# A change to a kernel

A Trainium2 kernel in raw Bass. Each change is traced through the code before it is run; then its result is given, and at the end why.

## The inputs

From the reference program:

~~~python
D_MODEL = 1024
BATCH = 1
SEQ = 1024
DEPTH = 1
DEC_BATCH = 8
DEC_SEQ = 4
PAST_LEN = 1024
PAGE_SIZE = 128
A_HEADS = 8
A_HD = 64
A_QK = 2 * A_HD
A_DV = 2 * A_HD
ROPE_THETA = 10000.0
Q_BLOCK = 128
B_HEADS = 8
B_DK = 128
B_DV = 128
CONV_W = 4
DN_CHUNK = 64
D_FF = 2816
NORM_EPS = 1e-6
A_Q_WIDTH = A_HEADS * A_QK
A_V_WIDTH = A_HEADS * A_DV
B_K_WIDTH = B_HEADS * B_DK
B_V_WIDTH = B_HEADS * B_DV
CONV_CH = 2 * B_K_WIDTH + B_V_WIDTH
IN_SPLITS = (A_Q_WIDTH, A_Q_WIDTH, A_V_WIDTH, CONV_CH, B_V_WIDTH, B_HEADS, B_HEADS, D_MODEL, D_MODEL)
D_IN = sum(IN_SPLITS)
kernel_name = "hybrid_diffattn_gdn_macaron_step"
~~~

The reference program's inputs, by name, type and shape:

~~~text
x_prompt: float32 [1, 1024, 1024]
x_sample: float32 [8, 4, 1024]
cache_k: float32 [1, 80, 128, 8, 128]
cache_v: float32 [1, 80, 128, 8, 128]
state_conv: float32 [1, 8, 3, 3072]
state_delta: float32 [1, 8, 8, 128, 128]
page_table: int32 [8, 8]
ffn1_pre_norm: float32 [1, 1024]
ffn1_w_in: float32 [1, 1024, 5632]
ffn1_w_out: float32 [1, 2816, 1024]
ffn1_post_norm: float32 [1, 1024]
mix_pre_norm: float32 [1, 1024]
w_in: float32 [1, 1024, 9232]
conv_w: float32 [1, 4, 3072]
lambda_q1: float32 [1, 64]
lambda_k1: float32 [1, 64]
lambda_q2: float32 [1, 64]
lambda_k2: float32 [1, 64]
attn_subln: float32 [1, 128]
a_log: float32 [1, 8]
dt_bias: float32 [1, 8]
delta_norm: float32 [1, 128]
w_a_out: float32 [1, 1024, 1024]
w_b_out: float32 [1, 1024, 1024]
w_o: float32 [1, 1024, 1024]
mix_post_norm: float32 [1, 1024]
ffn2_pre_norm: float32 [1, 1024]
ffn2_w_in: float32 [1, 1024, 5632]
ffn2_w_out: float32 [1, 2816, 1024]
ffn2_post_norm: float32 [1, 1024]
~~~

## The kernel

This version passes the check below. Parts that the changes do not touch are left out, as marked.

~~~python
from contextlib import ExitStack
import numpy as np
import concourse.bass as bass
from concourse import mybir
ALU = mybir.AluOpType
ACT = mybir.ActivationFunctionType
F32 = mybir.dt.float32
F32R = mybir.dt.float32r
I32 = mybir.dt.int32
AX = mybir.AxisListType
P = 128
D = 1024
KT = D // P
# ... lines 14 to 18 left out
CH = T // 3
FF = 2816
FT = FF // P
BLK = FT // 2
H = 8
HD = 64
# ... lines 25 to 36 left out
C_ID = 0
C_TRI = C_ID + P
# ... lines 39 to 79 left out
    half = HD // 2
# ... lines 81 to 91 left out
def wait(eng, s, value):
    if not (isinstance(value, int) and value <= 0):
        eng.wait_ge(s, value)
def semaphores(nc, ctx, prefix, taken_over=()):
# ... lines 96 to 133 left out
        after = {6: (3, 4, 5, 6, 7), 3: (5, 6), 0: ()}[extra]
# ... lines 135 to 158 left out
        sem = semaphores(nc, ctx, "at_")
# ... lines 160 to 173 left out
        subln_done, out_hi = sem("subln"), sem("out_hi")
# ... lines 175 to 673 left out
        sem = semaphores(nc, ctx, "sa_", m.keys_in + m.vals_in + [m.last_gate, m.gates_in])
# ... lines 675 to 690 left out
        unit_raw = kb[:, 1, :, :].rearrange("p t w -> p (t w)")[:, 0:2 * D].rearrange("p (u n) -> p u n", u=2)
# ... lines 692 to 702 left out
        half = slice(P // 2, P // 2 + GW)
# ... lines 704 to 984 left out
GW = 32 + H
def delta_heads(nc, m, w_in, w_next, pre_dram, gc_dram, oa_hi_dram, oa_lo_dram, oa_dram, o_dram, state, conv_prompt, conv_sample, delta_prompt, delta_sample):
    with ExitStack() as ctx:
        sem = semaphores(nc, ctx, "dl_", [m.pre_stored])
# ... lines 989 to 1005 left out
        cut_done, put_done, u_zero = (sem(n) for n in ("cut", "put", "u_zero"))
# ... lines 1007 to 1066 left out
        flat = sqs[:, :, :, :].rearrange("p t k d -> p (t k d)")
# ... lines 1068 to 1071 left out
        flat = kp[:, 0:2, :].rearrange("p t d -> p (t d)")
        g_t, b_t, g_tmp = (flat[:, i * NT * H:(i + 1) * NT * H].rearrange("p (t h) -> p t h", h=H) for i in range(3))
        g_seq = kd[0:NS, 0, 0:H * NB].rearrange("p (h b) -> p h b", b=NB)
        flat = kd[:, :, :].rearrange("p t d -> p (t d)")
# ... lines 1076 to 2028 left out
def ffn_units(nc, m, sem, w_in, w_out, d_hid, first_hi, first_lo, x, t_val, t_hi, t_lo, pair_mem, hid_hi, hid_lo, gb, rstd, pre, spans, acc, staged, quads=None):
    e = Memory()
    s_buf, ex_hi, ex_lo, raw_odd, tmp = pair_mem
    silu, hid = gb[:, 0, :], gb[:, 1, :]
    e.raw_full = [sem("raw_full0"), sem("raw_full1")]
    e.pair_full = [sem("pair_full0"), sem("pair_full1")]
    e.hi_done, e.lo_done, e.up_mm, e.s_made = (sem(n) for n in ("w_hi", "w_lo", "up_mm", "s_made"))
    e.gate_done, e.up_done, e.silu_done, e.h_done = (sem(n) for n in ("gate", "up", "silu", "h"))
    e.h_out = [sem("h_out0"), sem("h_out1")]
# ... lines 2038 to 2040 left out
    e.out_full = [sem(f"out_full{k}") for k in range(8)]
    e.out_hi, e.out_lo, e.out_mm = (sem(n) for n in ("out_hi", "out_lo", "out_mm"))
    e.hid_full = [sem(f"hid_full{k}") for k in range(4)]
    e.hid_hi, e.hid_lo = sem("hid_hi"), sem("hid_lo")
    e.y_squared, e.y_copied, e.y_pooled, e.y_summed, e.y_logged, e.y_rooted = (
        sem(n) for n in ("y_squared", "y_copied", "y_pooled", "y_summed", "y_logged", "y_rooted"))
# ... lines 2047 to 2054 stand in the diff
    wout = w_out.rearrange("o (t p) n -> p (o t) n", p=P)
    HALF = KT // 2
    N1 = 7 * (FT - 2)
# ... lines 2058 to 2061 left out
    flat = gb.rearrange("p a t -> p (a t)")
    def halves(a):
        return slice(a * HT, (a + 1) * HT)
# ... lines 2065 to 2189 left out
    def unit_slot(u, low_part):
        return (m.w_lo if low_part else m.w_hi)[:, u % 4 // 2, u % 2 * 512:u % 2 * 512 + 512]
    def unit_raw(u):
        k = u % 8
        return m.w_raw[:, k // 2, k % 2 * 512:k % 2 * 512 + 512] if k < 4 else s_buf[:, k - 4, :]
# ... lines 2195 to 2224 left out
        lo, hi = spans[c]
# ... lines 2226 to 2235 left out
        lo, hi = spans[c]
# ... lines 2237 to 2242 left out
    def hid_low(dve, n):
        c, k = divmod(n, FT)
        lo, hi = spans[c]
        dve.wait_ge(e.hid_hi, n + 1)
        nc.vector.tensor_tensor(hid_lo[:, k, 0:hi - lo], staged(c, n % 4)[:, 0:hi - lo], hid_hi[:, k, 0:hi - lo].bitcast(F32),
                                ALU.subtract).then_inc(e.hid_lo, 1)
# ... lines 2249 to 2280 stand in the diff
    def load_raw(sp, r):
        v, n = RAWS[r]
# ... lines 2283 to 2285 left out
        elif r < 8:
            sp.wait_ge(e.lo_done, 4 + N1)
        elif RAWS[r - 8][1] == 1:
            sp.wait_ge(e.w_sum, SUM_OF[RAWS[r - 8][0]])
        else:
# ... lines 2291 to 2296 stand in the diff
            half, k = divmod(v - NQ, FT)
# ... lines 2298 to 2365 stand in the diff
            act.wait_ge(e.out_mm, KH * (p - 1))
        nc.scalar.copy(x_slot(hid_hi, p, g), x_value(p, g)).then_inc(e.hid_hi, 1)
# ... lines 2368 to 2384 stand in the diff
        else:
            raw_there(act, RAW_OF[v])
        if v < 4:
# ... lines 2388 to 2403 stand in the diff
    def rest_high(act, n):
        act.wait_ge(e.hid_full[n % 4], 16 * (n // 4 + 1))
        act.wait_ge(e.out_mm, KH * 6 if n < 14 else KH * 7)
        nc.scalar.copy(rest_tile(hid_hi, n), staged(2, n % 4)[:, 0:WL]).then_inc(e.rest_hi, 1)
    def rest_low(pool, n):
        pool.wait_ge(e.rest_hi, n + 1)
        nc.gpsimd.tensor_tensor(rest_tile(hid_lo, n), staged(2, n % 4)[:, 0:WL], rest_tile(hid_hi, n).bitcast(F32), ALU.subtract).then_inc(e.rest_lo, 1)
    def pass_bank(p, half):
        b = 4 * (p % 2) + 2 * half
        return m.ps[:, b:b + 2, 0:W3]
    def block_of(i, j, half):
        return acc[j][:, HALF * i + 2 * half:HALF * i + 2 * half + 2, :]
    def read_act(act, q):
        if q in (0, 1, 2):
            act.wait_ge(e.out_mm, KH * (q + 1))
        if q == 0:
            act.wait_ge(e.up_sum, 2 * (FT - 2))
# ... lines 2421 to 2439 stand in the diff
            wait(dve, e.read_dve, READ_DVE[q - 1])
        if q == 1:
            if not second:
# ... lines 2443 to 2457 stand in the diff
            add_block(q, 1, 1)
# ... lines 2459 to 2468 stand in the diff
                load_pair(sp, t + 2)
# ... lines 2470 to 2481 stand in the diff
        def raws(v):
            nonlocal r
            while r < len(RAWS) and RAWS[r][0] <= v:
                load_raw(sp, r)
                r += 1
        for v in range(NQ):
# ... lines 2488 to 2503 stand in the diff
            elif p == 6 and k >= 3:
# ... lines 2505 to 2512 left out
    def quad_scalar(act, during):
        for v in range(NQ):
# ... lines 2515 to 2526 stand in the diff
                elif p == 1 and k in (2, 5, 7, 9):
                    x_high(act, 1 if k == 2 else 2, {2: 2, 5: 0, 7: 1, 9: 2}[k])
                elif k in (2, 4, 6) and 1 < p < 6:
                    x_high(act, p + 1, k // 2 - 1)
# ... lines 2531 to 2546 left out
    def quad_vector(dve, during):
# ... lines 2548 to 2581 stand in the diff
                v = NQ + h * FT + k
                if v + 3 < NQ + 2 * FT:
# ... lines 2584 to 2589 left out
                during(7 + h, k)
# ... lines 2591 to 2610 stand in the diff
            rest_low(pool, n)
        sum_pool(pool, 1, 6, 8)
        for n in range(13, FT):
            rest_low(pool, n)
# ... lines 2615 to 2710 left out
    def scalar(act, t_free, during):
# ... lines 2712 to 2717 left out
        for t in range(2, FT):
# ... lines 2719 to 2726 left out
            for i in range(7):
                if s + 6 + i < N1:
                    pair_high(act, s + 6 + i)
# ... lines 2730 to 2737 stand in the diff
                if i in (4, 6):
                    a = (i - 4) // 2
                    act.wait_ge(e.gate_done, 6 + 2 * (t - 2) + a + 1)
                    nc.scalar.activation(silu[:, halves(a)], silu[:, halves(a)], ACT.Silu).then_inc(e.silu_done, 1)
# ... lines 2742 to 2762 left out
    def classic_gate(dve, t, scale_in):
        for c in range(3):
# ... lines 2765 to 2770 left out
            scaled(silu, c, c).then_inc(e.gate_done, 1)
    def classic_up(dve, t):
        for c in range(3):
            if t == 0:
                dve.wait_ge(e.up_mm, 2 * c + 2)
            else:
                dve.wait_ge(e.up_mm, 9 + c + 1)
# ... lines 2778 to 2783 stand in the diff
            nc.vector.tensor_tensor(hid[:, cols(c)], hid[:, cols(c)], silu[:, cols(c)], ALU.mult).then_inc(e.h_done, 1)
# ... lines 2785 to 2791 stand in the diff
        classic_gate(dve, 0, scale_in)
# ... lines 2793 to 2803 left out
        for t in range(2, FT):
# ... lines 2805 to 2808 left out
            def next_low(i):
                if s + 6 + i < N1:
                    pair_low(dve, s + 6 + i)
# ... lines 2812 to 2823 stand in the diff
            next_low(0)
            if t > 2:
                pair_h(dve, t - 1, 1)
            dve.wait_ge(e.up_mm, 12 + s + 2)
# ... lines 2828 to 2841 left out
            dve.wait_ge(e.up_mm, 12 + s + 5)
            dve.wait_ge(e.h_done, 6 + 2 * (t - 3) + 1 if t > 2 else 6)
            nc.vector.tensor_tensor(g[0], a, two(rstd[:, halves(0)]), ALU.mult).then_inc(e.gate_done, 1)
            dve.wait_ge(e.up_sum, 2 * (t - 2) + 1)
            nc.vector.tensor_tensor(hid[:, halves(1)], hid[:, halves(1)], rstd[:, halves(1)], ALU.mult).then_inc(e.up_done, 1)
# ... lines 2847 to 2852 stand in the diff
            nc.vector.tensor_tensor(hid[:, halves(0)], hid[:, halves(0)], rstd[:, halves(0)], ALU.mult).then_inc(e.up_done, 1)
            dve.wait_ge(e.up_mm, 12 + s + 7)
            dve.wait_ge(e.h_done, 6 + 2 * (t - 2) if t > 2 else 6)
# ... lines 2856 to 2858 left out
            nc.vector.tensor_tensor(silu[:, halves(1)], silu[:, halves(1)], rstd[:, halves(1)], ALU.mult).then_inc(e.gate_done, 1)
# ... lines 2860 to 2880 left out
    def gpsimd(pool, x_dead, during=None):
        t_differences(pool)
        x_dead()
        for t in range(2, FT):
# ... lines 2885 to 2896 left out
            pool.wait_ge(e.s_made, n + 2)
# ... lines 2898 to 2904 stand in the diff
        first = t == 2
# ... lines 2906 to 2908 left out
        if i == 0:
            if first:
                pe.wait_ge(e.gate_done, 5)
# ... lines 2912 to 2957 left out
        lo, hi = spans[c]
# ... lines 2959 to 3008 left out
        lo, hi = spans[c]
# ... lines 3010 to 3013 left out
        lo, hi = spans[c]
        return flat[:, 0:hi - lo]
    def ring(c, o):
        lo, hi = spans[c]
        k = 1 + (o - 1) % 4
        return flat[:, k * WIDE:k * WIDE + hi - lo]
    def square(act, j):
        c, o = divmod(j, KT)
# ... lines 3022 to 3028 stand in the diff
        elif quads:
            act.wait_ge(e.out_mm, NQ + 24 * (o // 4) + tail(4 + o // 4) + o % 4 + 1)
# ... lines 3031 to 3046 left out
    def sum_pool(pool, c, first=1, end=None):
        for o in range(first, end or (8 if c < 2 else 4)):
            pool.wait_ge(e.y_squared, KT * c + o + 1)
            if o > 1:
                pool.wait_ge(e.y_pooled, 7 * c + o - 1)
            nc.gpsimd.tensor_tensor(total(c), total(c), ring(c, o), ALU.add).then_inc(e.y_pooled, 1)
    def sum_y(pe, c, bank):
        lo, hi = spans[c]
# ... lines 3055 to 3068 left out
        lo, hi = spans[c]
# ... lines 3070 to 3083 left out
    e.sum_pool, e.sum_y, e.root_y, e.norm = sum_pool, sum_y, root_y, norm
    e.total, e.ring, e.last_gain, e.square, e.part_count, e.READ_DVE = total, ring, None, square, part_count, READ_DVE
    e.sync, e.scalar, e.vector, e.gpsimd, e.tensor = sync, scalar, vector, gpsimd, tensor
    return e
def tokens_ffn(nc, m, keep, x_prompt, x_sample, gains, subln, dnorm, lams, a_log, dt_bias, state_conv, conv_w, w_in, w_out, d_resid, d_x, d_hid, w_next):
    with ExitStack() as ctx:
        sem = semaphores(nc, ctx, "f1_")
        place = lambda to, n, s, d=F32: to.enter_context(nc.sbuf_tensor("f1_" + n, s, d))
# ... lines 3092 to 3097 left out
        x_hi, x_lo, squared, halved, summed, logged, rooted = (
# ... lines 3099 to 3109 left out
        with ExitStack() as early:
            place(early, "s_again", [P, 4, 512])
            acc, res, u_ring = place(early, "acc", [P, KT, CH]), place(early, "res", [P, KT, CH]), place(early, "u_ring", [P, 2, CH])
# ... lines 3113 to 3132 left out
        flat = gb[:, :, :].rearrange("p a t -> p (a t)")
# ... lines 3134 to 3189 left out
            def during(h, k):
                if h == 1 and k == 6:
                    res_load(0)
                elif h in (2, 4) and k == 17:
                    res_spill(h // 2 - 1)
                elif h in (3, 5) and k == 16:
                    res_load((h - 1) // 2)
                elif h == 4 and k == 4:
                    sp.wait_ge(e.hid_lo, 3 * FT)
                    sp.wait_ge(alog_in, 32)
                    for n in range(3):
                        sp.dma_start(next_raw(n), w_next.rearrange("o (f p) n -> p (o f) n", p=P)[:, :, n * D:n * D + P]).then_inc(next_in[n], 16)
# ... lines 3202 to 3277 left out
            def during(h, k):
                c = h // 2 - 1
                if h in (2, 4):
                    if k == 6:
                        e.root_y(act, c, 4)
                    elif k == 14:
                        h_square(c)
                    elif k == 20:
                        h_root(c)
                elif h in (3, 5):
                    if 2 <= k < 2 + KT:
                        high_u(c, k - 2)
                    if h == 5 and k in (12, 14):
                        high_next((k - 12) // 2)
# ... lines 3292 to 3381 left out
            def during(h, k):
                c = h // 2 - 1
                if h in (2, 4):
                    if 8 <= k < 12:
                        e.norm(dve, c, 2 * (k - 8), POST)
                        e.norm(dve, c, 2 * (k - 8) + 1, POST)
                    elif k in (12, 13):
                        resid(c, k - 12)
                elif h in (3, 5):
                    if k == 1:
                        scale_u(c, 0)
                        scale_u(c, 1)
                    elif 2 <= k < 2 + KT:
                        low_u(c, k - 2)
                        if k < KT:
                            scale_u(c, k)
                    if h == 5 and k in (13, 15):
                        low_next((k - 13) // 2)
# ... lines 3400 to 3436 left out
        def _(pe):
# ... lines 3438 to 3513 left out
            def during(h, k):
                if h in (2, 4):
                    if k == 5:
                        e.sum_y(pe, h // 2 - 1, 4)
                    elif k == 18:
                        sum_h(h // 2 - 1)
# ... lines 3520 to 3534 left out
            pe.wait_ge(e.y_logged, 3)
# ... lines 3536 to 3542 stand in the diff
        raw_full, gate_in = [sem("raw_in0"), sem("raw_in1")], [sem("gate_in0"), sem("gate_in1")]
# ... lines 3544 to 3547 left out
        squared, pooled, summed, logged, rooted = (sem(n) for n in ("squared", "pooled", "summed", "logged", "rooted"))
        normed, added, x_hi, x_lo = (sem(n) for n in ("normed", "added", "x_hi", "x_lo"))
# ... lines 3550 to 3557 left out
        SPANS = [(0, 3 * P), (3 * P, 6 * P), (6 * P, T)]
# ... lines 3559 to 3568 left out
        with ExitStack() as early:
            hid_hi, hid_lo = place(early, "hid_hi", [P, FT, 3 * P], F32R), place(early, "hid_lo", [P, FT, 3 * P], F32R)
        t_hi, t_lo = place(ctx, "t_hi", [P, 4, HALF, T // 2], F32R), place(ctx, "t_lo", [P, 4, HALF, T // 2], F32R)
        gb = place(ctx, "gb", [P, 2, T])
        pair_mem, acc = m.pair_mem, [m.acc_chunk[:, c, :, :] for c in range(2)]
# ... lines 3574 to 3579 left out
        def staged_hid(c, k):
            return m.plain[:, 0, k, 0:3 * P] if c == 0 else m.plain[:, 0, k, T - 3 * P:T]
# ... lines 3582 to 3588 stand in the diff
        ident = m.cst[:, C_ID:C_ID + P]
        lows = m.plain[:, 1, :, :].rearrange("p f t -> p (f t)")
# ... lines 3591 to 3614 left out
        def _(sp):
# ... lines 3616 to 3622 left out
            def load(n):
                src = (w_a, w_b, w_o)[n // KT].rearrange("o (f p) n -> p (o f) n", p=P)
# ... lines 3625 to 3679 left out
            def during(h, k):
                if h == 5 and k == 0:
                    res_load(0)
                elif h == 6 and k == 0:
                    sp.wait_ge(e.hid_lo, e.part_count(6, 2))
                    sp.dma_start(res_last, d_resid[:, :, 6 * P:T]).then_inc(res_in_last, 16)
                elif h == 7 and k == 0:
                    res_load(1)
                elif h == 7 and k in (2, 3, 4):
                    store_row(k - 2)
                elif h == 8 and k in (0, 1, 2):
                    store_row(3 + k)
# ... lines 3692 to 3808 left out
            def during(h, k):
                if h == 3 and k in (7, 8, 9, 10):
                    e.square(act, k - 7)
                elif h == 5 and k in (1, 2):
                    e.square(act, 2 + 2 * k)
                    e.square(act, 3 + 2 * k)
                elif h == 5 and k == 7:
                    e.root_y(act, 0, 3)
                elif h == 6 and k in (5, 6):
                    e.square(act, 2 * k - 2)
                    e.square(act, 2 * k - 1)
                elif h == 6 and k in (7, 8, 9):
                    row(k - 7)
                elif h == 7 and k in (1, 2):
                    e.square(act, 10 + 2 * k)
                    e.square(act, 11 + 2 * k)
                elif h == 7 and k in (8, 10, 12):
                    res_row((k - 8) // 2)
                elif h == 7 and k == 9:
                    e.root_y(act, 1, 0)
                elif h == 7 and k in (18, 19, 21):
                    row({18: 3, 19: 4, 21: 5}[k])
# ... lines 3831 to 3933 left out
            def during(h, k):
                pairs = {(5, 9): (0, 0), (5, 10): (0, 1), (6, 1): (0, 2), (6, 3): (0, 3), (7, 10): (1, 0), (7, 11): (1, 1), (7, 12): (1, 2), (7, 13): (1, 3)}
                sums_of = {(6, 4): (0, 0), (6, 5): (0, 1), (7, 14): (1, 0), (7, 15): (1, 1)}
                if (h, k) in pairs:
                    c, f = pairs[h, k]
                    e.norm(dve, c, 2 * f, 5 * KT)
                    e.norm(dve, c, 2 * f + 1, 5 * KT)
                elif (h, k) in sums_of:
                    resid(*sums_of[h, k])
# ... lines 3943 to 3958 left out
        def _(pool):
# ... lines 3960 to 3970 left out
                nc.gpsimd.tensor_tensor(sums[:, cols(c)], sums[:, cols(c)], sq_even[:, cols(c)], ALU.add).then_inc(pooled, 1)
# ... lines 3972 to 3982 stand in the diff
        def _(pe):
# ... lines 3984 to 4085 left out
            def token_sums(o):
                pe.wait_ge(e.y_squared, 2 * KT + o + 1)
                src = e.ring(2, o) if o else e.total(2)
# ... lines 4089 to 4093 left out
            def during(h, k):
                if h == 5 and k == 6:
                    pe.wait_ge(e.read_dve, e.READ_DVE[4])
                    e.sum_y(pe, 0, 3)
                if h == 6 and k in (7, 8, 9):
                    turn(k - 7)
                if h == 7 and k in (7, 9, 11):
                    turn_residual((k - 7) // 2)
                if h == 7 and k == 8:
                    e.sum_y(pe, 1, 0)
                if h == 7 and k in (17, 18, 20):
                    turn({17: 3, 18: 4, 20: 5}[k])
                if h == 8 and k == 10:
                    pe.wait_ge(e.y_copied, HALF)
                    for t in range(3):
                        for f in range(HALF):
                            mm = turn_last(t, f)
                        mm.then_inc(turned_last, 1)
                if h == 8 and k == 12:
                    pe.wait_ge(e.y_pooled, 17)
                    token_sums(0)
# ... lines 4115 to 4129 left out
def program(nc, io):
    with ExitStack() as ctx:
# ... lines 4132 to 4134 left out
        m.d_const, m.d_rope = io["c_const"], io["c_rope"]
# ... lines 4136 to 4141 stand in the diff
        d_oa_lo = nc.dram_tensor("d_oa_lo", (H, P, T), F32, kind="Internal").ap()
        d_gc = nc.dram_tensor("d_gc", (H, T), F32, kind="Internal").ap()
        d_pre = nc.dram_tensor("d_pre", (GW, T), F32, kind="Internal").ap()
        d_ob = nc.dram_tensor("d_ob", (H, P, T), F32, kind="Internal").ap()
        m.cst = sb("cst", [P, NCONST])
# ... lines 4147 to 4153 left out
            m.plain = sb("plain", [P, 2, KT, T], to=early)
# ... lines 4155 to 4203 left out
        with ExitStack() as early:
            sb("pair_s_again", [P, 4, 512], to=early)
# ... lines 4206 to 4212 stand in the diff
        "lambda_q1", "lambda_k1", "lambda_q2", "lambda_k2", "attn_subln", "a_log", "dt_bias", "delta_norm",
        "w_a_out", "w_b_out", "w_o", "mix_post_norm", "ffn2_pre_norm", "ffn2_w_in", "ffn2_w_out", "ffn2_post_norm"]
_OUTS = [("y_prompt", (1, LP, D)), ("y_sample", (NB, LS, D)),
# ... lines 4216 to 4219 left out
def kernel(**inputs):
# ... lines 4221 to 4223 left out
    arrays, io = {}, {}
    named = {n: np.ascontiguousarray(inputs[n]) for n in _INS}
    named["c_const"], named["c_rope"] = shape_constants()
    for name, a in named.items():
        arrays[f"in_{name}_dram"] = a
        io[name] = nc.dram_tensor(f"in_{name}_dram", a.shape, mybir.dt.from_np(a.dtype), kind="ExternalInput").ap()
    for name, shape in _OUTS:
        io[name] = nc.dram_tensor(f"out_{name}_dram", shape, F32, kind="ExternalOutput").ap()
# ... lines 4232 to 4234 left out
~~~

## The check

Each version is built for the chip and then run in the instruction-level simulator with its race detector on. The run must end, and the outputs must be finite and agree with the reference within bounds. A version can fail by a data race, a semaphore race, a deadlock, NaN or inf, wrong values, a read of memory that it has not written, or a refusal by the build. The simulator fills memory that was never written with NaN and refuses most reads of bytes that still belong to an earlier tile.

## Change 1, to the kernel above

~~~diff
--- before.py
+++ after.py
@@ -2047,8 +2047,11 @@
     e.y_normed, e.h_resid = sem("y_normed"), sem("h_resid")
     if quads:
         e.first_in = [sem(f"first_in{g}") for g in range(3)]
-        e.quad_in = [[sem(f"quad_in{a}{b}") for b in range(2)] for a in range(2)]
-        e.w_sum, e.x_sum, e.x_sum_pool = (sem(n) for n in ("w_sum", "x_sum", "x_sum_pool"))
+        e.quad_in = {p: sem(f"quad_in{p}") for p in (1, 2, 4, 5, 6)}
+        e.w_sum, e.x_sum, e.x_out = (sem(n) for n in ("w_sum", "x_sum", "x_out"))
+        e.w_copied, e.w_added = [sem("w_copied0"), sem("w_copied1")], sem("w_added")
+        e.added = {p: sem(f"x_added{p}") for p in (0, 4, 5, 6)}
+        d_w, d_first, d_sum = quads
         e.rest_hi, e.rest_lo = sem("rest_hi"), sem("rest_lo")
         e.read_act, e.read_dve = sem("read_act"), sem("read_dve")
     win = w_in.rearrange("o (f p) n -> p (o f) n", p=P)
@@ -2249,32 +2252,24 @@
     KH = FT // 2
     W3 = 3 * P
     WL = T - 2 * W3
-    GROUPS = ((0, 4), (4, 7), (7, KH))
-    SOURCES = (((1, 1),), ((0, 1), (1, 1)), ((0, 0), (1, 0)), ((0, 0), (1, 1)), ((1, 0), (1, 1)), ((0, 0),), ((0, 1), (0, 0)))
-    MINUS = (4, 6)
+    GROUPS = ((0, 4), (4, 8), (8, KH))
+    SOURCES = (((1, 1),), None, None, None, ((1, 0), (1, 1)), ((0, 0),), ((0, 1), (0, 0)))
+    PAIRED = {1: ((0, 1), (1, 1)), 2: ((0, 0), (1, 0)), 3: ((0, 0), (1, 1))}
     NQ = 7 * KH
-    RAWS = [(KH * p + k, n) for p in range(7) for k in range(KH) for n in range(len(SOURCES[p]))] + [(v, 0) for v in range(NQ, NQ + 2 * FT)]
+    RAWS = [(KH * p + k, n) for p in range(7) for k in range(KH) for n in range(len(SOURCES[p] or (0,)))] + [(v, 0) for v in range(NQ, NQ + 2 * FT)]
     RAW_OF = {v: r for r, (v, n) in enumerate(RAWS) if n == 0}
     SUM_OF = {v: i + 1 for i, v in enumerate(v for v, n in RAWS if n == 1)}
-    X_SUM = {pg: i + 1 for i, pg in enumerate([(0, 0), (0, 1), (0, 2)] + [(p, g) for p in (3, 4, 5, 6) for g in (0, 2)])}
-    X_SUM_POOL = {3: 1, 4: 2, 5: 3, 6: 4}
+    COPIES = [(p, k) for p in PAIRED for k in range(KH)]
     READ_ACT = (4, 6, 8, 8, 8, 8, 8)
     READ_DVE = (0, 2, 4, 8, 10, 14, 16)
     plain = [m.plain[:, a, HALF * b:HALF * (b + 1), :].rearrange("p f t -> p (f t)").rearrange("p (k n) -> p k n", n=W3) for a in range(2) for b in range(2)]
-    B11, B12, B21, B22 = plain[3], plain[2], plain[0], plain[1]
-    scratch = {0: flat[:, 0:4 * W3].rearrange("p (k n) -> p k n", n=W3), 1: m.cst[:, C_TRI:C_TRI + 3 * W3].rearrange("p (k n) -> p k n", n=W3),
-               2: flat[:, 0:4 * W3].rearrange("p (k n) -> p k n", n=W3)}
+    HOME = {1: plain[3], 2: plain[0], 3: plain[3], 4: plain[2], 5: plain[1], 6: plain[3]}
+    FIRST = (m.plain[:, 0, 0:4, 0:W3], m.plain[:, 1, 0:4, 0:W3], plain[1][:, 0:KH - 8, :])
     def part_count(p, g):
         return 3 * p + g + 1
-    def first_part(a, g):
-        return m.plain[:, a, 0:GROUPS[g][1] - GROUPS[g][0], 0:W3]
     def x_value(p, g):
         lo, hi = GROUPS[g]
-        if p == 0:
-            return first_part(0, g)
-        if p == 3:
-            return scratch[g]
-        return {1: B11, 2: B22, 4: B21, 5: B22, 6: B12}[p][:, lo:hi, :]
+        return FIRST[g] if p == 0 else HOME[p][:, lo:hi, :]
     def x_slot(buf, p, g):
         lo, hi = GROUPS[g]
         return buf[:, KH * (p % 2) + lo:KH * (p % 2) + hi, :]
@@ -2291,6 +2286,11 @@
             sp.wait_ge(e.out_lo, RAWS[r - 8][0] + 1)
         if v < NQ:
             p, k = divmod(v, KH)
+            if p in PAIRED:
+                if k == 0:
+                    sp.wait_ge(e.w_added, 16 * len(COPIES))
+                sp.dma_start(unit_raw(r), d_w[p - 1, k]).then_inc(e.out_full[r % 8], 16)
+                return
             a, half = SOURCES[p][n]
             k += KH * a
         else:
@@ -2298,68 +2298,82 @@
         sp.dma_start(unit_raw(r), wout[:, k, half * 512:half * 512 + 512]).then_inc(e.out_full[r % 8], 16)
     def raw_there(eng, r):
         eng.wait_ge(e.out_full[r % 8], 16 * (r // 8 + 1))
+    def copy_pairs(sp, t):
+        for p, k in COPIES[2 * (t - 2):2 * (t - 1)]:
+            a, half = PAIRED[p][0]
+            sp.dma_start(d_w[p - 1, k], wout[:, k + KH * a, half * 512:half * 512 + 512]).then_inc(e.w_copied[t % 2], 16)
+    def add_pairs(pool, t):
+        if 2 * (t - 2) < len(COPIES):
+            pool.wait_ge(e.w_copied[t % 2], 16 * (2 * ((t - 2) // 2) + len(COPIES[2 * (t - 2):2 * (t - 1)])))
+        for p, k in COPIES[2 * (t - 2):2 * (t - 1)]:
+            a, half = PAIRED[p][1]
+            pool.dma_start(d_w[p - 1, k], wout[:, k + KH * a, half * 512:half * 512 + 512], accum_op=ALU.add).then_inc(e.w_added, 16)
+    def hid_part(s, b):
+        return d_hid[s, :, W3 * b:W3 * b + W3]
+    def store_sums(sp, t):
+        for d in (d_first, d_sum):
+            sp.dma_start(d[t], hid[:, 0:W3]).then_inc(e.x_out, 16)
+    def add_stored(pool, s):
+        j = s - KH
+        if s < KH:
+            for a in range(2):
+                pool.wait_ge(e.h_out[a], 16 * (s + 1))
+            pool.wait_ge(e.x_out, 32 * (s + 1))
+            wait(pool, e.added[6], 16 * s)
+            pool.dma_start(d_sum[s], hid_part(s, 1), accum_op=ALU.add).then_inc(e.added[6], 16)
+            return
+        pool.wait_ge(e.h_out[0], 16 * (s + 1))
+        if j == 0:
+            pool.wait_ge(e.x_out, 32 * KH)
+            pool.wait_ge(e.added[6], 16 * KH)
+        wait(pool, e.added[0], 16 * j)
+        pool.dma_start(d_first[j], hid_part(s, 0), accum_op=ALU.add).then_inc(e.added[0], 16)
+        pool.wait_ge(e.h_out[1], 16 * (s + 1))
+        pool.dma_start(hid_part(j, 1), hid_part(s, 1), accum_op=ALU.add).then_inc(e.added[5], 16)
+    def add_lower(pool, s):
+        pool.wait_ge(e.added[0], 16 * (s - KH + 1))
+        pool.dma_start(hid_part(s, 0), hid_part(s, 1), accum_op=ALU.add).then_inc(e.added[4], 16)
     def load_first_parts(sp, g):
         lo, hi = GROUPS[g]
-        if g == 0:
+        if g < 2:
             sp.wait_ge(e.up_mm, 12 + N1 - 6)
         else:
-            sp.wait_ge(e.hid_lo, part_count(0, g - 1))
-        sp.wait_ge(e.h_out[0], 16 * (KH + hi))
-        for a in range(2):
-            sp.dma_start(first_part(a, g), d_hid[KH * (1 - a) + lo:KH * (1 - a) + hi, :, 0:W3].rearrange("k p n -> p k n")).then_inc(e.first_in[g], 16)
-    def load_quad(sp, a, b, k):
+            sp.wait_ge(e.up_mm, 12 + N1)
+        sp.wait_ge(e.added[0], 16 * hi)
+        sp.dma_start(FIRST[g], d_first[lo:hi].rearrange("k p n -> p k n")).then_inc(e.first_in[g], 16)
+    def load_quad(sp, p, k):
         if k == 0:
-            if (a, b) in ((0, 0), (1, 1)):
+            if p == 1:
                 sp.wait_ge(e.up_mm, 12 + N1)
+            elif p == 6:
+                sp.wait_ge(e.hid_lo, part_count(3, 2))
             else:
-                sp.wait_ge(e.hid_lo, part_count(0, 2))
-            if (a, b) == (1, 1):
+                sp.wait_ge(e.up_mm, 12 + N1)
+                sp.wait_ge(e.hid_lo, part_count(0, {2: 0, 4: 1, 5: 2}[p]))
+            if p in e.added:
+                sp.wait_ge(e.added[p], 16 * KH)
+            elif p == 2:
                 for s in range(2):
                     sp.wait_ge(e.h_out[s], 16 * FT)
-        sp.dma_start(((B11, B12), (B21, B22))[a][b][:, k, :], d_hid[KH * a + k, :, W3 * b:W3 * b + W3]).then_inc(e.quad_in[a][b], 16)
-    def quad_there(eng, a, b):
-        eng.wait_ge(e.quad_in[a][b], 16 * KH)
-    def x_sum(eng, engine, p, g, done):
+        src = {1: (k, 0), 2: (KH + k, 1), 4: (KH + k, 0), 5: (k, 1)}
+        sp.dma_start(HOME[p][:, k, :], d_sum[k] if p == 6 else hid_part(*src[p])).then_inc(e.quad_in[p], 16)
+    def quad_there(eng, p):
+        eng.wait_ge(e.quad_in[p], 16 * KH)
+    def x_sum(dve, g):
         lo, hi = GROUPS[g]
         part = slice(lo, hi)
+        quad_there(dve, 2)
+        dve.wait_ge(e.hid_lo, part_count(1, g))
+        nc.vector.tensor_tensor(HOME[3][:, part, :], HOME[1][:, part, :], HOME[2][:, part, :], ALU.subtract).then_inc(e.x_sum, 1)
+    def x_high(act, p, g):
         if p == 0:
-            eng.wait_ge(e.first_in[g], 32)
-            x, y, op = first_part(0, g), first_part(1, g), ALU.subtract
+            act.wait_ge(e.first_in[g], 16)
         elif p == 3:
-            quad_there(eng, 0, 0)
-            quad_there(eng, 1, 1)
-            if g == 1:
-                eng.wait_ge(e.gate_done, 6 + 2 * (FT - 2))
-                eng.wait_ge(e.up_done, 6 + 2 * (FT - 2))
-            elif g == 0:
-                for s in range(2):
-                    eng.wait_ge(e.h_out[s], 16 * FT)
-            else:
-                eng.wait_ge(e.hid_lo, part_count(3, 0))
-            x, y, op = B11[:, part, :], B22[:, part, :], ALU.add
-        elif p == 4:
-            quad_there(eng, 1, 0)
-            quad_there(eng, 1, 1)
-            x, y, op = B21[:, part, :], B22[:, part, :], ALU.add
-        elif p == 5:
-            quad_there(eng, 0, 1)
-            eng.wait_ge(e.hid_lo, part_count(2, 2))
-            x, y, op = B12[:, part, :], B22[:, part, :], ALU.subtract
+            act.wait_ge(e.x_sum, g + 1)
         else:
-            eng.wait_ge(e.x_sum, X_SUM[5, 2])
-            eng.wait_ge(e.x_sum_pool, X_SUM_POOL[5])
-            x, y, op = B11[:, part, :], B12[:, part, :], ALU.add
-        engine.tensor_tensor(x_value(p, g), x, y, op).then_inc(done, 1)
-    def x_high(act, p, g):
+            quad_there(act, p)
         if p == 1:
-            quad_there(act, 0, 0)
             act.wait_ge(e.up_mm, 12 + N1)
-        elif p == 2:
-            quad_there(act, 1, 1)
-        elif p and g == 1:
-            act.wait_ge(e.x_sum_pool, X_SUM_POOL[p])
-        else:
-            act.wait_ge(e.x_sum, X_SUM[p, g])
         if p == 0:
             act.wait_ge(e.up_mm, 12 + N1 - 7 + (2, 3, 4, 6)[(GROUPS[g][1] * W3 - 1) // (HALF * HT)])
         elif p >= 2:
@@ -2368,17 +2382,18 @@
     def x_low(dve, p, g):
         dve.wait_ge(e.hid_hi, part_count(p, g))
         nc.vector.tensor_tensor(x_slot(hid_lo, p, g), x_value(p, g), x_slot(hid_hi, p, g).bitcast(F32), ALU.subtract).then_inc(e.hid_lo, 1)
-    def w_sum(pool, v):
+    def w_sum(dve, v):
         r = RAW_OF[v]
-        raw_there(pool, r)
-        raw_there(pool, r + 1)
-        op = ALU.subtract if v // KH in MINUS else ALU.add
-        nc.gpsimd.tensor_tensor(unit_raw(r), unit_raw(r), unit_raw(r + 1), op).then_inc(e.w_sum, 1)
+        raw_there(dve, r)
+        raw_there(dve, r + 1)
+        nc.vector.tensor_tensor(unit_raw(r), unit_raw(r), unit_raw(r + 1), ALU.subtract).then_inc(e.w_sum, 1)
     def used(v):
         if v < NQ:
             return v + 1
         h, k = divmod(v - NQ, FT)
         return NQ + 24 * h + (k + 1 if k < tail(4 + h) else tail(4 + h) + 4)
+    def lower_rest(v):
+        return v >= NQ and (v - NQ) % FT >= KH
     def w_high(act, v):
         if v in SUM_OF:
             act.wait_ge(e.w_sum, SUM_OF[v])
@@ -2388,16 +2403,23 @@
             act.wait_ge(e.up_mm, 12 + N1 - 10 + v + 1)
         else:
             act.wait_ge(e.out_mm, used(v - 4))
-        nc.scalar.copy(unit_slot(v, False), unit_raw(RAW_OF[v])).then_inc(e.out_hi, 1)
+        if lower_rest(v):
+            nc.scalar.mul(unit_slot(v, False), unit_raw(RAW_OF[v]), -1.0).then_inc(e.out_hi, 1)
+        else:
+            nc.scalar.copy(unit_slot(v, False), unit_raw(RAW_OF[v])).then_inc(e.out_hi, 1)
     def w_low(dve, v):
         dve.wait_ge(e.out_hi, v + 1)
+        if lower_rest(v):
+            nc.vector.scalar_tensor_tensor(out=unit_slot(v, True), in0=unit_raw(RAW_OF[v]), scalar=-1.0, in1=unit_slot(v, False).bitcast(F32),
+                                           op0=ALU.mult, op1=ALU.subtract).then_inc(e.out_lo, 1)
+            return
         nc.vector.tensor_tensor(unit_slot(v, True), unit_raw(RAW_OF[v]), unit_slot(v, False).bitcast(F32), ALU.subtract).then_inc(e.out_lo, 1)
     def rest_tile(buf, n):
         at = KH * W3 + n * WL if n < 14 else (n - 14) * WL
         return buf.rearrange("p k n -> p (k n)")[:, at:at + WL]
     def load_rest(sp, n):
         if n < 4:
-            sp.wait_ge(e.hid_lo, part_count(4, 2))
+            sp.wait_ge(e.hid_lo, part_count(3, 2))
         else:
             sp.wait_ge(e.rest_lo, n - 3)
         sp.dma_start(staged(2, n % 4)[:, 0:WL], d_hid[n, :, 2 * W3:T]).then_inc(e.hid_full[n % 4], 16)
@@ -2421,19 +2443,22 @@
             act.wait_ge(e.gate_sum, FT - 2)
             for i in (1, 0):
                 for half in range(2):
-                    nc.scalar.copy(block_of(i, 0, half), pass_bank(q, half)).then_inc(e.read_act, 1)
+                    nc.scalar.mul(block_of(i, 0, half), pass_bank(q, half), -1.0).then_inc(e.read_act, 1)
         elif q == 1:
             for half in range(2):
                 nc.scalar.mul(block_of(1, 1, half), pass_bank(q, half), -1.0).then_inc(e.read_act, 1)
         elif q == 2:
             for half in range(2):
-                nc.scalar.copy(block_of(0, 1, half), pass_bank(q, half)).then_inc(e.read_act, 1)
-    def add_block(q, i, j):
+                nc.scalar.mul(block_of(0, 1, half), pass_bank(q, half), -1.0).then_inc(e.read_act, 1)
+    def add_block(q, i, j, sign=1.0):
         for half in range(2):
             y = block_of(i, j, half)
-            if q == 1:
-                nc.vector.wait_ge(e.read_act, READ_ACT[0] + half + 1)
-            nc.vector.tensor_tensor(y, pass_bank(q, half), y, ALU.add).then_inc(e.read_dve, 1)
+            if q in (1, 2):
+                nc.vector.wait_ge(e.read_act, READ_ACT[q - 1] + half + 1)
+            if sign > 0:
+                nc.vector.tensor_tensor(y, pass_bank(q, half), y, ALU.add).then_inc(e.read_dve, 1)
+            else:
+                nc.vector.scalar_tensor_tensor(out=y, in0=pass_bank(q, half), scalar=-1.0, in1=y, op0=ALU.mult, op1=ALU.add).then_inc(e.read_dve, 1)
     def read_dve(dve, q, second):
         if not second:
             dve.wait_ge(e.out_mm, KH * (q + 1))
@@ -2443,15 +2468,12 @@
                 add_block(q, 1, 0)
         elif q == 2:
             if not second:
-                for half in range(2):
-                    y = block_of(0, 0, half)
-                    dve.wait_ge(e.read_act, READ_ACT[1] + half + 1)
-                    nc.vector.scalar_tensor_tensor(out=y, in0=pass_bank(q, half), scalar=-1.0, in1=y, op0=ALU.mult, op1=ALU.add).then_inc(e.read_dve, 1)
+                add_block(q, 0, 0)
         elif q == 3:
             add_block(q, *((1, 1) if second else (0, 0)))
         elif q == 4:
             if not second:
-                add_block(q, 0, 0)
+                add_block(q, 0, 0, -1.0)
         elif q == 5:
             add_block(q, *((1, 1) if second else (0, 1)))
         elif not second:
@@ -2459,10 +2481,12 @@
     def quad_sync(sp, before_odd, during):
         load_pair(sp, 2)
         store_h(sp, 0, 0)
+        store_sums(sp, 0)
         store_h(sp, 0, 1)
         before_odd()
         load_pair(sp, 3)
         store_h(sp, 1, 0)
+        store_sums(sp, 1)
         store_h(sp, 1, 1)
         for t in range(2, FT - 1):
             if t + 2 < FT:
@@ -2470,12 +2494,15 @@
             else:
                 for r in range(4):
                     load_raw(sp, r)
+            copy_pairs(sp, t)
             store_h(sp, t, 0)
+            if t < KH:
+                store_sums(sp, t)
             store_h(sp, t, 1)
-        load_first_parts(sp, 0)
+        for g in range(2):
+            load_first_parts(sp, g)
         for r in range(4, 8):
             load_raw(sp, r)
-        load_first_parts(sp, 1)
         store_h(sp, FT - 1, 0)
         store_h(sp, FT - 1, 1)
         r = 8
@@ -2488,16 +2515,24 @@
             p, k = divmod(v, KH)
             raws(v + 6 if p else v + 8)
             if v == 0:
+                for n in range(4):
+                    load_quad(sp, 1, n)
+            elif v == 1:
+                for n in range(4, 8):
+                    load_quad(sp, 1, n)
+            elif v == 2:
+                for n in range(8, KH):
+                    load_quad(sp, 1, n)
+            elif v == 3:
                 load_first_parts(sp, 2)
-            elif v <= 6:
-                for n in range(2 * v - 2, min(2 * v, KH)):
-                    load_quad(sp, 0, 0, n)
-            elif v <= 17:
-                load_quad(sp, 1, 1, v - 7)
-            elif v <= 28:
-                load_quad(sp, 1, 0, v - 18)
+            elif 5 <= v <= 15:
+                load_quad(sp, 2, v - 5)
+            elif 22 <= v <= 32:
+                load_quad(sp, 4, v - 22)
             elif 33 <= v <= 43:
-                load_quad(sp, 0, 1, v - 33)
+                load_quad(sp, 5, v - 33)
+            elif 44 <= v <= 54:
+                load_quad(sp, 6, v - 44)
             elif v == 62:
                 for n in range(4):
                     load_rest(sp, n)
@@ -2515,12 +2550,10 @@
             p, k = divmod(v, KH)
             w_high(act, v + 3)
             if p == 0:
-                if k == 0:
-                    x_high(act, 0, 1)
-                elif k == 4:
+                if k == 5:
                     x_high(act, 0, 2)
-                elif k in (8, 9):
-                    x_high(act, 1, k - 8)
+                elif k in (7, 9):
+                    x_high(act, 1, (k - 7) // 2)
             else:
                 if k == 0:
                     read_act(act, p - 1)
@@ -2548,34 +2581,29 @@
         for v in range(NQ):
             p, k = divmod(v, KH)
             w_low(dve, v + 3)
+            if v + 4 in SUM_OF:
+                w_sum(dve, v + 4)
             if p == 0:
-                if k == 0:
-                    x_low(dve, 0, 1)
-                elif k == 4:
-                    x_sum(dve, nc.vector, 0, 2, e.x_sum)
-                elif k == 5:
+                if k == 6:
                     x_low(dve, 0, 2)
-                elif k in (9, 10):
-                    x_low(dve, 1, k - 9)
+                elif k in (8, 10):
+                    x_low(dve, 1, k // 2 - 4)
             elif p == 1:
                 if k in (3, 6, 8, 10):
                     x_low(dve, 1 if k == 3 else 2, {3: 2, 6: 0, 8: 1, 10: 2}[k])
             else:
-                summed = p + 1 in X_SUM_POOL
                 if k == 0:
                     read_dve(dve, p - 1, False)
-                elif k == 1 and summed:
-                    x_sum(dve, nc.vector, p + 1, 0, e.x_sum)
+                elif k == 1 and p == 2:
+                    x_sum(dve, 0)
                 elif k == 2:
+                    if p == 2:
+                        x_sum(dve, 1)
                     read_dve(dve, p - 1, True)
-                elif k == 3 and p < 6:
-                    x_low(dve, p + 1, 0)
-                elif k == 4 and summed:
-                    x_sum(dve, nc.vector, p + 1, 2, e.x_sum)
-                elif k == 5 and p < 6:
-                    x_low(dve, p + 1, 1)
-                elif k == 7 and p < 6:
-                    x_low(dve, p + 1, 2)
+                elif k in (3, 5, 7) and p < 6:
+                    x_low(dve, p + 1, (k - 3) // 2)
+                elif k == 4 and p == 2:
+                    x_sum(dve, 2)
             during(p, k)
         for h in range(2):
             for k in range(FT):
@@ -2591,20 +2619,10 @@
         for j in range(20, 24):
             copy_out(dve, j)
     def quad_gpsimd(pool, during):
-        for p in (1, 2, 3, 4):
-            for k in range(KH):
-                w_sum(pool, KH * p + k)
-                if k == 3 and p + 1 in X_SUM_POOL:
-                    x_sum(pool, nc.gpsimd, p + 1, 1, e.x_sum_pool)
-            during(p)
-        x_sum(pool, nc.gpsimd, 6, 1, e.x_sum_pool)
-        during(5)
-        for k in range(KH):
-            w_sum(pool, KH * 6 + k)
-            if k >= 6:
-                rest_low(pool, k - 6)
+        for n in range(8):
+            rest_low(pool, n)
         sum_pool(pool, 1, 1, 4)
-        for n in range(5, 11):
+        for n in range(8, 11):
             rest_low(pool, n)
         sum_pool(pool, 1, 4, 6)
         for n in range(11, 13):
@@ -2730,8 +2748,8 @@
                 elif i in (3, 4, 5):
                     (w_high if quads else unit_high)(act, i - 3)
                 if quads:
-                    if t == FT - 1 and i == 3:
-                        x_high(act, 0, 0)
+                    if t == FT - 1 and i in (3, 5):
+                        x_high(act, 0, (i - 3) // 2)
                 elif t == FT - 1 and i in EARLY:
                     for n in EARLY[i]:
                         hid_high(act, n)
@@ -2778,6 +2796,8 @@
                 if c == 0:
                     for a in range(2):
                         dve.wait_ge(e.h_out[a], 16)
+                    if quads:
+                        dve.wait_ge(e.x_out, 32)
             scaled(hid, 3 + c, c).then_inc(e.up_done, 1)
             dve.wait_ge(e.silu_done, 3 * t + c + 1)
             dve.wait_ge(e.up_done, 3 * t + c + 1)
@@ -2785,7 +2805,11 @@
     def pair_h(dve, t, a):
         dve.wait_ge(e.silu_done, 6 + 2 * (t - 2) + a + 1)
         dve.wait_ge(e.up_done, 6 + 2 * (t - 2) + 2 - a)
-        nc.vector.tensor_tensor(hid[:, halves(a)], hid[:, halves(a)], silu[:, halves(a)], ALU.mult).then_inc(e.h_done, 1)
+        if not quads or t < KH:
+            nc.vector.tensor_tensor(hid[:, halves(a)], hid[:, halves(a)], silu[:, halves(a)], ALU.mult).then_inc(e.h_done, 1)
+            return
+        nc.vector.scalar_tensor_tensor(out=hid[:, halves(a)], in0=hid[:, halves(a)], scalar=-1.0, in1=silu[:, halves(a)],
+                                       op0=ALU.mult, op1=ALU.mult).then_inc(e.h_done, 1)
     def vector(dve, scale_in, between, during):
         two = lambda y: y.rearrange("p (b n) -> p b n", b=2)
         u2, u3 = two(tmp[:, 0, :]), two(tmp[:, 1, :])
@@ -2812,12 +2836,10 @@
                 elif i in (3, 4, 5):
                     (w_low if quads else unit_low)(dve, i - 3)
                 if quads:
-                    if t == FT - 1 and i == 2:
-                        x_sum(dve, nc.vector, 0, 0, e.x_sum)
-                    elif t == FT - 1 and i == 3:
+                    if t == FT - 1 and i == 4:
                         x_low(dve, 0, 0)
                     elif t == FT - 1 and i == 6:
-                        x_sum(dve, nc.vector, 0, 1, e.x_sum)
+                        x_low(dve, 0, 1)
                 elif t == FT - 1 and i in EARLY:
                     for n in EARLY[i]:
                         hid_low(dve, n)
@@ -2847,6 +2869,8 @@
             next_low(4)
             dve.wait_ge(e.up_mm, 12 + s + 6)
             dve.wait_ge(e.h_out[0], 16 * t)
+            if quads and t <= KH:
+                dve.wait_ge(e.x_out, 32 * t)
             nc.vector.tensor_tensor(up[0], c, u2, ALU.add).then_inc(e.up_sum, 1)
             next_low(5)
             dve.wait_ge(e.up_sum, 2 * (t - 1))
@@ -2898,7 +2922,18 @@
             nc.gpsimd.tensor_tensor(s_buf[:, 3, :], r[:, 0, 512:1024], s_buf[:, 1, :], ALU.subtract).then_inc(e.s_made, 1)
             if t == 2:
                 t_low_pool(pool)
+            if quads:
+                if t > 2:
+                    add_pairs(pool, t - 1)
+                if t > 2 + KH:
+                    add_lower(pool, t - 3)
+                add_stored(pool, t - 2)
         if quads:
+            add_stored(pool, FT - 2)
+            add_lower(pool, FT - 2)
+            add_stored(pool, FT - 1)
+            add_lower(pool, FT - 1)
+            during()
             quad_gpsimd(pool, during)
     def product(pe, t, i):
         s = 7 * (t - 2) + i
@@ -3022,7 +3057,8 @@
         src = result(j)[0]
         if quads and c < 2:
             if j == 0:
-                act.wait_ge(e.hid_lo, part_count(3, 2))
+                for s in range(2):
+                    act.wait_ge(e.h_out[s], 16 * FT)
             i = (o + HALF) % KT if c == 0 else o
             act.wait_ge(e.read_dve, ((10, 2), (12, 16))[c][i // HALF])
             src = acc[c][:, i, :]
@@ -3536,7 +3572,7 @@
             next_unit(2, 0)
             pe.wait_ge(h_logged, 3)
             next_unit(2, 1)
-def outputs_ffn(nc, m, keep, w_a, w_b, w_o, gates, ob_dram, d_resid, d_hid, w_in, w_out, y_prompt, y_sample):
+def outputs_ffn(nc, m, keep, w_a, w_b, w_o, gates, ob_dram, d_resid, d_hid, d_quads, w_in, w_out, y_prompt, y_sample):
     with ExitStack() as ctx:
         sem = semaphores(nc, ctx, "op_", [m.last_states])
         place = lambda to, n, s, d=F32: to.enter_context(nc.sbuf_tensor("op_" + n, s, d))
@@ -3582,7 +3618,7 @@
         sums, sq_even = gb[:, 0, :], gb[:, 1, :]
         spare = m.cst[:, C_TRI:C_TRI + T]
         e = ffn_units(nc, m, sem, w_in, w_out, d_hid, first_hi, first_lo, m.acc, t_val, t_hi, t_lo, pair_mem, hid_hi, hid_lo, gb[:, :, :], spare, 4 * KT,
-                      SPANS, acc, staged_hid, quads=True)
+                      SPANS, acc, staged_hid, quads=d_quads)
         e.last_gain = m.gain[:, 5 * KT:6 * KT]
         block = ctx.enter_context(nc.Block())
         yp = y_prompt.rearrange("o (t p) d -> (o t) p d", p=P)
@@ -3972,11 +4008,8 @@
             halve(1)
             halve(2)
             pool.wait_ge(summed, 4)
-            def during(h):
-                if h == 4:
-                    e.sum_pool(pool, 0, 1, 4)
-                elif h == 5:
-                    e.sum_pool(pool, 0, 4, KT)
+            def during():
+                e.sum_pool(pool, 0)
             e.gpsimd(pool, lambda: pool.wait_ge(spilled, 48), during)
             e.sum_pool(pool, 2)
         @block.tensor
@@ -4136,6 +4169,9 @@
         d_resid = nc.dram_tensor("d_resid", (P, KT, T), F32, kind="Internal").ap()
         d_x = nc.dram_tensor("d_x", (P, KT, T), F32, kind="Internal").ap()
         d_hid = nc.dram_tensor("d_hid", (FT, P, T), F32, kind="Internal").ap()
+        d_quads = (nc.dram_tensor("d_w_sums", (3, FT // 2, P, 512), F32, kind="Internal").ap(),
+                   nc.dram_tensor("d_first", (FT // 2, P, 3 * P), F32, kind="Internal").ap(),
+                   nc.dram_tensor("d_sum", (FT // 2, P, 3 * P), F32, kind="Internal").ap())
         d_gates = nc.dram_tensor("d_gates", (2 * KT, P, T), F32, kind="Internal").ap()
         d_oa = nc.dram_tensor("d_oa", (P, T), F32, kind="Internal").ap()
         d_oa_hi = nc.dram_tensor("d_oa_hi", (H, P, T), F32, kind="Internal").ap()
@@ -4206,7 +4242,7 @@
             m.acc_chunk = sb("acc_chunk", [P, 2, KT, 3 * P], to=early)
         sb("acc2", [P, KT, T])
         m.acc = m.acc_early
-        outputs_ffn(nc, m, ctx, io["w_a_out"], io["w_b_out"], io["w_o"], d_gates, d_ob, d_resid, d_hid, io["ffn2_w_in"], io["ffn2_w_out"],
+        outputs_ffn(nc, m, ctx, io["w_a_out"], io["w_b_out"], io["w_o"], d_gates, d_ob, d_resid, d_hid, d_quads, io["ffn2_w_in"], io["ffn2_w_out"],
                     io["y_prompt"], io["y_sample"])
 _INS = ["x_prompt", "x_sample", "cache_k", "cache_v", "state_conv", "state_delta", "page_table",
         "ffn1_pre_norm", "ffn1_w_in", "ffn1_w_out", "ffn1_post_norm", "mix_pre_norm", "w_in", "conv_w",
~~~

### Trace

1. Hunks, in order.
 - Semaphores: `quad_in` is keyed by pass; `x_out`, `w_copied`, `w_added` and `added` (0, 4, 5, 6) are new; `d_w, d_first, d_sum = quads`.
 - Tables: GROUPS becomes (0,4),(4,8),(8,11); PAIRED, COPIES, HOME and FIRST are new.
 - `load_raw`: passes 1, 2, 3 read weight sums from `d_w`.
 - New DMA helpers: `copy_pairs`, `add_pairs`, `store_sums`, `add_stored`, `add_lower`.
 - `load_first_parts`, `load_quad`, `x_sum`, `x_high`, `w_sum`: new sources and waits; `w_sum` moves to the vector queue.
 - `w_high`, `w_low`: negated for the lower rest units.
 - `read_act`, `add_block`, `read_dve`: signs changed.
 - `quad_sync`, `quad_scalar`, `quad_vector`, `quad_gpsimd`: schedules changed.
 - `classic_up`, `pair_h`, `vector`: `x_out` waits, h negated for t >= KH.
 - `gpsimd`: the DMA adds placed in the t loop and after it.
 - `square`, `outputs_ffn`, `program`: wait, signature and three DRAM tensors.

2. Constants. FF = 2816 and P = 128 give FT = 22, KH = 11, N1 = 140, NQ = 77, W3 = 384. COPIES has 3·11 = 33 entries.

3. Signs. Is the seven-pass product still the same? Stored upper tiles are B11, B12; lower ones are -B21, -B22.
 - Pass 0: `d_first` = B11 - B21, the negative of the old operand; `read_act` q 0 multiplies by -1.
 - Pass 2: operand -B22. `read_act` q 2 changes from copy to mul -1, and `read_dve` q 2 from -1 to plain add.
 - Pass 3: `HOME[1] - HOME[2]` = B11 + B22, as before.
 - Pass 4: -(B21 + B22), and `add_block(q, 0, 0, -1.0)` cancels it.
 - Pass 5: B12 - B22. Pass 6: B11 + B12. Both match.
 - Rest units: `(v - NQ) % FT >= KH` negates the weight; the low part is -raw - hi. All signs agree.

4. Weight copies. Trip t = 2 copies items 0, 1 on `w_copied[0]`, t = 3 items 2, 3 on `w_copied[1]`, t = 18 item 32. The wait for t = 18 is 16·(2·8 + 1) = 272; even trips 2..16 give 16 copies and trip 18 one, 17·16 = 272. Can the copies of t + 2 fill the count of t? SP's trip t + 2 first runs `load_pair(sp, t + 4)`; the line with its wait is left out, so this ordering is not settled here. `add_pairs` runs for 2..20, covering all 33, and `w_added` reaches the 528 that `load_raw` asks.

5. `hid` reuse. `store_sums` reads `hid[:, 0:W3]` and adds 32 to `x_out` per t. Vector waits `x_out` 32 in `classic_up`, then 32·t for t = 2..11, beside `h_out[0]` 16·t. At t = 11 the value is 352 = 32·11, the last store. The overwrite is covered.

6. Order among the DRAM adds. The Trainium skill says that an accumulating DMA next to another access of the same bytes can lose a write, and that only a completion wait orders DMAs.
 - `d_sum[s]` waits both `h_out` and `x_out`; `d_first[j]` waits `x_out` 352 and `h_out[0]`.
 - `hid_part(j, 1)` is altered only after `added[6]` >= 176, so `d_sum` has read it.
 - `add_lower` alters `hid_part(s, 0)` only after `added[0]` >= 16·(s - 10), so `d_first` has read it. Each reuse has its wait.

7. Does Pool waiting on h stall the pair differences in a circle? Pool trip t waits for h of t - 2, made by `pair_h(dve, t - 1, 1)` in vector trip t - 1, whose own pair Pool already made. Vector trip t wants Pool's trip t + 1, which follows. No circle appears in the printed lines.

8. Do the counts of the four `added` semaphores reach 16·KH = 176? `load_quad` at k == 0 has `if p in e.added: sp.wait_ge(e.added[p], 16 * KH)`. The Pool loop is `for t in range(2, FT)`, so t = 2..21.
 - `add_stored(pool, t - 2)` covers 0..19, then the tail calls FT - 2 = 20 and FT - 1 = 21. s = 0..10 gives `added[6]` 176; s = 11..21 gives `added[0]` and `added[5]` 176 each.
 - `add_lower(pool, t - 3)` runs under `if t > 2 + KH`, that is t > 13. t = 14 gives s = 11, t = 17 gives 14, t = 21 gives 18. That is 8 calls.
 - The tail calls `add_lower(pool, FT - 2)` and `add_lower(pool, FT - 1)`, s = 20 and 21. That is 2 calls.
 - s = 19 appears in neither. `added[4]` ends at 10·16 = 160.

9. Can anything else raise `added[4]`? The dictionary is made in this change, and the only increment to key 4 is `.then_inc(e.added[4], 16)` in `add_lower`. The diff shows no other caller. So 176 is never met.

10. Where it bites. `quad_sync` at v = 22 calls `load_quad(sp, 4, 0)`: `up_mm` and `hid_lo` >= 2 pass, then the wait for 176 against 160 holds SP for ever. SP loads no further weight units after `raws(28)`, nor any `quad_in4` tile. Scalar's `quad_there(act, 4)` wants 176 and stops, and vector, PE and the output stores stop behind it. Had it gone on, tile 19 would have lacked its sum.

11. Remaining places.
 - Buffers: plain[i] holds 11·384 = 4224 columns. HOME[2] waits `hid_lo` 1 (FIRST[0] used), HOME[4] waits 2, HOME[5] waits 3, and HOME[6] over HOME[3] waits 12 after the last `x_low(3, 2)`.
 - `x_sum` overwrites HOME[1] after `part_count(1, g)`.
 - `read_dve` q 2 waits `read_act` 7 and 8 before touching the bank scalar reads. These hold.

12. Weighing. The missing `add_lower` for s = 19 is certain on every schedule: an unreachable semaphore value at v = 22. The `w_copied` ordering is only an unseen question. The forecast is that the run will stop with SP waiting on `added[4]`, a deadlock.

Verdict before the run: it deadlocks (chance of passing: 3 in 100).

### Result

The version deadlocked.

~~~text
DeadlockException: Deadlock detected!
simulate(): machine quiescent with 31 timeline(s) still parked — deadlock:
  core 0 I-32508: parked on SemWait { wait: SyncWait { sync_type: semaphore, id: 221, ant_name: Some("op_x_added4"), wait_mode: sem_ge_imm, wait_value: Some(176), wait_reg: None }, receive_overhead_ns: 0 }
  core 0 I-33911: parked on SemWait { wait: SyncWait { sync_type: semaphore, id: 186, ant_name: Some("op_out_full5"), wait_mode: sem_ge_imm, wait_value: Some(64), wait_reg: None }, receive_overhead_ns: 4 }
  core 0 I-35881: parked on SemWait { wait: SyncWait { sync_type: semaphore, id: 189, ant_name: Some("op_out_hi"), wait_mode: sem_ge_imm, wait_value: Some(30), wait_reg: None }, receive_overhead_ns: 7 }
  core 0 I-36629: parked on SemWait { wait: SyncWait { sync_type: semaphore, id: 198, ant_name: Some("op_y_squared"), wait_mode: sem_ge_imm, wait_value: Some(2), wait_reg: None }, receive_overhead_ns: 35 }
  core 0 I-42714: parked on SemWait { wait: SyncWait { sync_type: semaphore, id: 190, ant_name: Some("op_out_lo"), wait_mode: sem_ge_imm, wait_value: Some(30), wait_reg: None }, receive_overhead_ns: 29 }
[cut]
~~~

## Trying a fix

Step 8 already found this. The first parked line, `op_x_added4` at 176, is the wait in `load_quad(sp, 4, 0)`, against the step's total of 160. The repair must supply the absent `add_lower` for s = 19, in order before the tail's calls; lowering the count would leave tile 19 unsummed.

~~~diff
--- before.py
+++ after.py
@@ -2930,4 +2930,5 @@
                 add_stored(pool, t - 2)
         if quads:
+            add_lower(pool, FT - 3)
             add_stored(pool, FT - 2)
             add_lower(pool, FT - 2)
~~~

`add_lower` now runs for s = 11 to 21, so `added[4]` reaches 11·16 = 176. The new call waits for `added[0]` at 144, which `add_stored(pool, 19)` supplies after the last loop trip's waits on both `h_out` semaphores, so its tile is stored and already read by `d_first[8]`. No new circle appears. The remaining risk is a fault hidden behind v = 22, in passes 4 to 6, or in a left-out wait such as the one in `load_pair`. Chance of passing: 80 in 100.

The patched version passed the check.

The run confirms that `added[4]` reaches 176 and that nothing hidden behind v = 22 fails in the simulator; the patched version was not run on a chip. The patch cures the fault and gives up no part of the change; no other printed place needs mending.

One clause of the forecast is false: "after the last loop trip's waits on both `h_out` semaphores". The add that raises `added[0]` is issued between those two waits.

## Why change 1 failed

The rule comes from the code: a wait above the total of all increments is never met. Before the change there was no `added` semaphore to count: `load_quad` waited for `up_mm`, `hid_lo` and `h_out`, and `x_sum` summed the lower tiles after they were loaded. A chip would hang too, by the code's arithmetic and the Trainium skill's account of unsatisfiable semaphore waits in "Debugging Trainium Hangs" (not run).

The trace in hindsight. The forecast was right, by the right cause; step 8 decided it. Step 10 is false in one point: "Scalar's `quad_there(act, 4)` wants 176 and stops". That call comes at v = 35 (p = 3, k = 2). Scalar stops earlier, at v = 26, in `w_high(act, 29)`, on `out_full[5]` >= 64, because unit 29 was not loaded. Step 7 slips in an index: with Pool's t, the call in vector trip t - 1 that makes h of t - 2 is `pair_h(dve, t - 2, 1)`; its conclusion does not change. Step 4 left the order of the two `w_copied` trips open, since the wait in `load_pair` is left out. The patched version passes with those lines unchanged, which settles that doubt and the closures of steps 3, 5, 6, 7 and 11 for the simulator only.

To carry over. When a per-tile call is delayed by some trips inside a pipelined loop, list the tiles covered by the loop and by the tail and compare the total of increments with the consumer's wait; where the last trip of the loop is that of the last tile, the tail needs one call for each trip of delay, here three.
